# A change to a kernel

A Trainium2 kernel in raw Bass. Each change is traced through the code before it is run; then its result is given, and at the end why.

## The inputs

From the reference program:

~~~python
D_MODEL = 1024
BATCH = 1
SEQ = 128
DEPTH = 2
DEC_BATCH = 1
DEC_SEQ = 128
PAST_LEN = 128
GRID_W = 64
ROPE_BASE = 10000.0
NORM_EPS = 1e-6
QBLK = 128
GLA_HEADS = 4
GLA_DK = 32
GLA_DV = 64
GLA_GATE_RANK = 16
GLA_GATE_NORM = 16.0
GLA_CHUNK = 64
MLA_HEADS = 4
MLA_Q_RANK = 256
MLA_KV_RANK = 128
MLA_NOPE = 64
MLA_ROPE = 32
MLA_DV = 64
RET_HEADS = 4
RET_DK = 64
RET_DV = 64
RET_CHUNK = 64
GQA_HEADS = 4
GQA_KV_HEADS = 2
GQA_HD = 64
WINDOW = 128
WBLK = 128
MIX_W = GLA_HEADS * GLA_DV + MLA_HEADS * MLA_DV + RET_HEADS * RET_DV + GQA_HEADS * GQA_HD
IN_SPLITS = (
    GLA_HEADS * GLA_DK, GLA_HEADS * GLA_DK, GLA_HEADS * GLA_DV, GLA_HEADS * GLA_DV, GLA_GATE_RANK, GLA_GATE_RANK,
    MLA_Q_RANK, MLA_KV_RANK, MLA_ROPE,
    RET_HEADS * RET_DK, RET_HEADS * RET_DK, RET_HEADS * RET_DV, RET_HEADS * RET_DV,
    GQA_HEADS * GQA_HD, GQA_KV_HEADS * GQA_HD, GQA_KV_HEADS * GQA_HD,
)
IN_WIDTH = sum(IN_SPLITS)
D_FF = 2816
N_EXPERTS = 8
TOP_K = 2
~~~

The reference program's inputs, by name, type and shape:

~~~text
x_prompt: float32 [1, 128, 1024]
x_sample: float32 [1, 128, 1024]
state_gla: float32 [1, 2, 2, 4, 32, 64]
state_ret: float32 [1, 2, 2, 4, 64, 64]
cache_mla_ckv: float32 [1, 2, 128, 128]
cache_mla_krope: float32 [1, 2, 128, 32]
cache_gqa_k: float32 [1, 2, 2, 128, 64]
cache_gqa_v: float32 [1, 2, 2, 128, 64]
c: float32 [1, 1024]
c_ctx: float32 [1024]
norm1_g: float32 [2, 1024]
norm2_g: float32 [2, 1024]
final_norm_g: float32 [1024]
w_mod: float32 [2, 1024, 6144]
b_mod: float32 [2, 6144]
w_in: float32 [2, 1024, 2752]
w_out: float32 [2, 1024, 1024]
gla_gate_w: float32 [2, 2, 16, 128]
gla_gate_b: float32 [2, 2, 128]
mla_q_norm_g: float32 [2, 256]
mla_w_q_up: float32 [2, 256, 384]
mla_kv_norm_g: float32 [2, 128]
mla_w_kv_up: float32 [2, 128, 512]
ret_decay: float32 [2, 2, 4]
gqa_sink: float32 [2, 4]
ffn_w_gate: float32 [1, 1024, 2816]
ffn_w_up: float32 [1, 1024, 2816]
ffn_w_down: float32 [1, 2816, 1024]
moe_router: float32 [1, 1024, 8]
moe_w_gate: float32 [1, 8, 1024, 3584]
moe_w_up: float32 [1, 8, 1024, 3584]
moe_w_down: float32 [1, 8, 3584, 1024]
~~~

## The kernel

This version passes the check below. Parts that the changes do not touch are left out, as marked.

~~~python
from contextlib import ExitStack
import numpy as np
import concourse.bass as bass
from concourse import mybir
F32 = mybir.dt.float32
U32 = mybir.dt.uint32
I32 = mybir.dt.int32
ALU = mybir.AluOpType
ACT = mybir.ActivationFunctionType
AX = mybir.AxisListType.X
P = 128
NS = 2
# ... lines 13 to 15 left out
LEVELS = 7
# ... lines 17 to 37 left out
TILES = 3
CAP = 32 * TILES
FEW = 64
def constant_table():
# ... lines 42 to 49 left out
    for level in range(LEVELS):
        half = 64 >> level
# ... lines 52 to 65 left out
    put("iota", np.tile(t, (P, 1)))
    return out
def hybrid_step(nc, io):
    D = io["x_prompt"].shape[-1]
    L = io["w_in"].shape[0]
    KT = D // P
    D_FF = io["ffn_w_gate"].shape[-1]
    E, D_FFE = io["moe_w_gate"].shape[1], io["moe_w_gate"].shape[-1]
    H = 4
    HALF, QUARTER = D // 2, D // 4
# ... lines 76 to 89 left out
    for layer in range(L):
# ... lines 91 to 106 left out
    with ExitStack() as ctx:
        def sb(name, shape, dt=F32):
            return ctx.enter_context(nc.sbuf_tensor(name, shape, dt))
        def sem(name):
            return ctx.enter_context(nc.semaphore(name))
# ... lines 112 to 124 left out
        assert len(moe_at) == MOE_SLOTS and 2 * PAGE <= N_FIXED - CCOL["masks"][0] and 2 * PAGE + D <= NS * IN_WIDTH
        final_g = arena[:, at_proj + 2 * PAGE:at_proj + 2 * PAGE + D]
        x = sb("x", [P, NS, D])
        hT = sb("hT", [P, KT, NS * P])
        row = sb("row", [P, NS, D])
        mixed = sb("mixed", [P, 768])
        scratch = sb("scratch", [P, 5504])
        o_scratch = sb("o_scratch", [P, 4, 256])
# ... lines 133 to 137 left out
        ones32 = sb("ones32", [1, 32])
        pick = sb("pick", [P, NS, P])
        stat = sb("stat", [P, 160])
        half_neg = sb("half_neg", [P, 4])
# ... lines 142 to 161 left out
        moe_w = sb("moe_w", [P, NS, E + 1])
        moe_m = sb("moe_m", [P, NS, E + 1])
        moe_pos = sb("moe_pos", [P, NS, E + 1])
        moe_spill = sb("moe_spill", [P, NS, E])
# ... lines 166 to 171 stand in the diff
            v = buf[:, at:at + n]
            if len(shape) == 2:
                v = v.rearrange("p (a b) -> p a b", a=shape[0])
            if len(shape) == 3:
                v = v.rearrange("p (a b c) -> p a b c", a=shape[0], b=shape[1])
            return v
        def take(at, *shape):
            return cut(scratch, at, *shape)
# ... lines 180 to 185 left out
        o_sum = [cut(area, 4480, 256), cut(area, 4480, 256), o_scratch[:, 0, :], o_scratch[:, 2, :]]
        o_sq = [cut(area, 4736, 256), cut(area, 4736, 256), o_scratch[:, 1, :], o_scratch[:, 3, :]]
        o_e = [o_scratch[:, 0:2, :], o_scratch[:, 2:4, :]]
        o_ss = [stat[:, 64 + 8 * k:68 + 8 * k] for k in range(4)]
        o_rs = [stat[:, 68 + 8 * k:72 + 8 * k] for k in range(4)]
        r_qT = [take(3840, H, P), cut(area, 1664, H, P)]
        r_kT = [take(4352, H, P), cut(area, 2176, H, P)]
        r_att = [take(4864, H, P), cut(area, 2688, H, P)]
        r_kd = take(2048, 2, 256)
        rope_t = [row[:, 0, 256 * k:256 * k + 256] for k in range(4)]
        g_st = row[:, 1, 0:512].rearrange("p (d n) -> p d n", d=2)
        r_st = row[:, 1, 512:1024].rearrange("p (a n) -> p a n", a=2 * H)
        a_q = [take(0, H, 96), cut(area, 0, H, 96)]
        a_k = [take(384, 1, H, 96), cut(area, 384, 2, H, 96)]
        a_v = [take(768, 1, H, 64), cut(area, 1152, 2, H, 64)]
        a_qT = [take(1024, H, P), cut(area, 1664, H, P)]
        a_kT = [take(1536, 1, H, P), cut(area, 2176, 2, H, P)]
        a_p = [take(2048, H, P), cut(area, 3200, H, 256)]
        a_pT = [take(2560, 1, H, P), cut(area, 4224, 2, H, P)]
        m_q, m_ckv = [take(3072, 256), cut(area, 5248, 256)], [take(3328, P), cut(area, 5504, P)]
        m_qT = [take(3456, 3, P), cut(area, 5632, 4, P)]
        m_ss, m_vs, m_rs = stat[:, 96:100], stat[:, 100:104], stat[:, 104:108]
        def a_stat(s, k):
            return stat[:, 112 + 24 * s + 4 * k:116 + 24 * s + 4 * k]
        A_SHIFT, A_SUM, A_SINK, A_SINK_EXP, A_MAX, A_INV = range(6)
        f_sg, f_hid = take(0, 2, 256), take(512, 4, 256)
        t_logit, t_top, t_idx = take(4096, NS, 8), take(4112, NS, 8), take(4128, NS, 8)
        t_w, t_count = take(4144, NS, 8), take(4160, 8)
        f_y = take(0, NS, D)
        e_h = take(2048, KT, CAP)
        e_sg = take(2048 + KT * CAP, 3, P)
# ... lines 217 to 222 stand in the diff
        s_sg, s_hid = e_h.rearrange("p k n -> p (k n)")[:, 0:256], e_hid.rearrange("p a b c -> p (a b c)")[:, 0:256]
        def c(name):
            lo, hi = CCOL[name]
            return const[:, lo:hi]
# ... lines 227 to 231 left out
        ident = c("ident")
# ... lines 233 to 235 left out
        def last(v, n):
            return v.unsqueeze(2).to_broadcast([v.shape[0], v.shape[1], n])
        def mid(v, n):
            return v.unsqueeze(1).to_broadcast([v.shape[0], n, v.shape[1]])
        loaded = [sem(f"page_loaded_{i}") for i in range(MOE_SLOTS)]
        const_in, x_in, params_in, final_g_in = sem("const_in"), sem("x_in"), sem("params_in"), sem("final_g_in")
        const_set = sem("const_set")
# ... lines 243 to 278 left out
        h_back, h_rows_act, h_rows_dve, places_done = (sem("h_back"), sem("h_rows_act"), sem("h_rows_dve"),
                                                       sem("places_done"))
        sel_ready, sel_w_ready, sel_w_turned, sel_wT_ready, gather_done, gathered_act, gathered_dve = (
            sem("sel_ready"), sem("sel_w_ready"), sem("sel_w_turned"), sem("sel_wT_ready"), sem("gather_done"),
            sem("gathered_act"), sem("gathered_dve"))
        hid_turned, hidT_ready, y_copied_act, y_copied_dve, scatter_done, y_added = (
            sem("hid_turned"), sem("hidT_ready"), sem("y_copied_act"), sem("y_copied_dve"), sem("scatter_done"),
            sem("y_added"))
        spill_loaded = [sem("spill_loaded_0"), sem("spill_loaded_1")]
# ... lines 288 to 293 stand in the diff
        N_PARAMS = 12 + 2 * H + 1
        def slot_of(key):
            return page_at[key] % SLOTS
# ... lines 297 to 309 left out
        def run_view(at, block, step):
            base = run_sums[:, at:at + 1]
            return bass.AP(tensor=base.tensor, offset=base.offset, ap=[list(base.ap[0]), [block, P // block], *step])
        def spill_if_any(eng):
            return eng.If(eng.value_load(moe_most[:], min_val=0, max_val=NS * P) > CAP)
        def y_part(q, t):
            return ps[32 * q:32 * q + 32, t // 2, QUARTER * (t % 2):QUARTER * (t % 2) + QUARTER]
        def y_row_part(q, t):
            return e_y[32 * t:32 * t + 32, QUARTER * q:QUARTER * q + QUARTER]
# ... lines 319 to 322 left out
        def _(sp):
            def source(key):
                kind, layer, i, kt = key
                if kind == "mod_bias":
                    return io["b_mod"][layer:layer + 1, i * PAGE:(i + 1) * PAGE]
                if kind == "mod":
                    return io["w_mod"][layer, kt * P:(kt + 1) * P, i * PAGE:(i + 1) * PAGE]
# ... lines 330 to 348 left out
            def wait_used(key):
                kind, layer, i, kt = key
                if kind == "mod_bias":
                    sp.wait_ge(mod_bias_used, 3 * layer + i + 1)
                elif kind == "mod":
                    sp.wait_ge(mod_used, KT * (3 * layer + i) + kt + 1)
                elif kind == "w_in":
                    sp.wait_ge(w_in_used, IN_PAGES * layer + i + 1)
                elif kind == "w_out":
                    sp.wait_ge(w_out_used, (KT // 2) * layer + i + 1)
                elif kind == "down":
                    sp.wait_ge(down_done, FF * (i + 1))
                else:
                    sp.wait_ge(gu_done, FF * (i + 1))
            for n, key in enumerate(pages):
                if n >= SLOTS:
                    wait_used(pages[n - SLOTS])
                sp.dma_start(target(key), source(key)).then_inc(loaded[n % SLOTS], 16)
            gate_v = io["moe_w_gate"][0].rearrange("e (k p) n -> e p k n", p=P)
            up_v = io["moe_w_up"][0].rearrange("e (k p) n -> e p k n", p=P)
            down_v = io["moe_w_down"][0].rearrange("e (b p) n -> e p b n", p=P)
            def expert_source(e, kind, i):
                if kind == "down":
                    return down_v[bass.ds(e, 1), :, FF * i:FF * i + FF, :].rearrange("e p b n -> p (e b) n")
                w = gate_v if kind == "gate" else up_v
                return w[bass.ds(e, 1), :, :, 256 * i:256 * i + 256].rearrange("e p k n -> p (e k) n")
            def load_expert_page(e, j):
# ... lines 376 to 379 left out
                else:
                    w, half = (gate_v, up_v)[k % 2], slice(KT // 2 * (k // 2), KT // 2 * (k // 2 + 1))
                    dst, src = KT // 2, w[bass.ds(e, 1), :, half, 512 * u:512 * u + 512].rearrange("e p k n -> p (e k) n")
                sp.dma_start(arena[:, at:at + PAGE].rearrange("p (b n) -> p b n", b=dst), src)\
                    .then_inc(loaded[j % MOE_SLOTS], 16)
            def wait_expert_page_used(e, j):
                u = j // 6
                if j % 6 >= 4:
                    sp.wait_ge(down_done, e * UNITS + (DENSE_BLOCKS + u + 1))
                else:
                    sp.wait_ge(gu_done, e * MOE_TILES + (DENSE_BLOCKS + TILES * (u + 1)))
            for j in range(MOE_SLOTS):
                if j < SLOTS:
                    wait_used([pages[n] for n in range(j, n_pages, SLOTS)][-1])
                elif j == SLOTS:
                    sp.wait_ge(x_mixed, 2 * L - 1)
# ... lines 396 to 402 left out
                    load_expert_page(e + 1, j)
            for j in range(MOE_SLOTS, MOE_PAGES):
                wait_expert_page_used(E - 1, j - MOE_SLOTS)
# ... lines 406 to 412 stand in the diff
                    with sp.If(count > CAP):
                        for u in range(SPILL_UNITS):
                            sp.wait_ge(spill_down, e * SPILL_BLOCKS + max(1, 1 + FF * (u - 1)))
                            for k, kind in enumerate(("gate", "up", "down")):
                                at = PAGE * (3 * (u % 2) + k)
                                dst = arena[:, at:at + PAGE].rearrange("p (b n) -> p b n", b=2 if kind == "down" else KT)
                                sp.dma_start(dst, expert_source(e, kind, u)).then_inc(spill_loaded[u % 2], 16)
                    with sp.Else():
                        sp.wait_ge(spill_down, e * SPILL_BLOCKS + 1)
                        for half in range(2):
                            sp.sem_inc(spill_loaded[half], 16 * 3 * SPILL_UNITS // 2)
            for s, name in enumerate(("y_prompt", "y_sample")):
                sp.wait_ge(final_ready, s + 1)
                sp.dma_start(io[name][0], row[:, s, :]).then_inc(finished, 16)
            sp.wait_ge(finished, 32)
        @block.gpsimd
        def _(pool):
            g = nc.gpsimd
            steps = [0]
            def link(ins):
                steps[0] += 1
                ins.then_inc(pool_step, 1)
                pool.wait_ge(pool_step, steps[0])
            with nc.allow_non_contiguous_dma(reason="vectors of one number per partition"):
                pool.dma_start(cond_raw[:, 0, :], io["c_ctx"].rearrange("(k p) -> p k", p=P)).then_inc(cond_in, 16)
                pool.dma_start(cond_raw[:, 1, :], io["c"][0].rearrange("(k p) -> p k", p=P)).then_inc(cond_in, 16)
            table = CCOL["scan"][0]
            pool.dma_start(x[:, 0, :], io["x_prompt"][0]).then_inc(x_in, 16)
# ... lines 441 to 447 stand in the diff
                with nc.allow_non_contiguous_dma(reason="vectors of one number per partition"):
                    for k, name in enumerate(("norm1_g", "norm2_g")):
                        pool.dma_start(gT[:, k, :], io[name][layer].rearrange("(k p) -> p k", p=P)).then_inc(gains_in, 16)
                pool.dma_start(decay[:], io["ret_decay"][layer:layer + 1].rearrange("l d h -> l (d h)").to_broadcast([P, 2 * H]))\
                    .then_inc(gains_in, 16)
            def rstd(m):
                for s in range(NS):
                    pool.wait_ge(var_ready, NS * m + s + 1)
                    g.tensor_tensor(stat[:, 4 + s:5 + s], stat[:, 2 + s:3 + s], half_neg[:, 0:1],
# ... lines 457 to 477 left out
            def rope(v, n, d):
# ... lines 479 to 485 left out
                link(g.tensor_tensor(x1, ta, tb, ALU.subtract))
                return g.tensor_tensor(x2, tc, td, ALU.add)
# ... lines 488 to 492 left out
            for layer in range(L):
# ... lines 494 to 501 left out
                def o_power(k):
                    pool.wait_ge(o_var, k + 1)
                    g.tensor_tensor(o_rs[k % 4], o_ss[k % 4], half_neg[:], ALU.pow).then_inc(o_rstd, 1)
# ... lines 505 to 507 left out
                g.tensor_tensor(m_rs, m_vs, half_neg[:], ALU.pow).then_inc(m_rstd, 1)
# ... lines 509 to 526 left out
                rope(proj[:, 1, COL["aq"][0]:COL["ak"][1]].rearrange("p (h d) -> p h d", h=6), 6, 64).then_inc(roped, 1)
                store(io["new_cache_gqa_k"][0, layer].rearrange("h t d -> t h d"), heads(pj(0, "ak"), 2))
                store(io["new_cache_gqa_v"][0, layer].rearrange("h t d -> t h d"), heads(pj(0, "av"), 2))
                o_power(4 * layer + 2)
# ... lines 531 to 540 stand in the diff
        def _(pe):
            mm, turn = nc.tensor.matmul, nc.tensor.transpose
            def mod_steps(i, lo, hi):
                layer, third = i // 3, i % 3
                for step in range(lo, hi):
                    if step == 0:
                        if i:
                            pe.wait_ge(mod_kept, i)
                        key, left = ("mod_bias", layer, third, 0), ones32[:]
# ... lines 550 to 552 left out
                    for q in range(4):
                        right = page(key)[0:1, 512 * q:512 * q + 512] if step == 0 else page(key)[:, 512 * q:512 * q + 512]
                        ins = mm(ps[32 * q:32 * q + 32, 7, :], left, right, start=(step == 0), stop=(step == KT))
                    ins.then_inc(mod_used if step else mod_bias_used, 1)
            def mod_turn(i):
                pe.wait_ge(mod_rows, i + 1)
                for j in range(4):
                    ins = turn(ps[:, 7, P * j:P * j + P], mod_row[:, 0, P * j:P * j + P], ident)
                ins.then_inc(mod_turned, 1)
            def spread_gate(layer, g):
                if g:
                    pe.wait_ge(gate_kept, 2 * layer + 1)
                for half in range(2):
                    q = 2 * g + half
                    for s in range(NS):
                        ins = mm(ps[:, 2 * s + half, :], pick[32 * q:32 * q + 2, s, :], mod_row[32 * q:32 * q + 2, 1, :],
# ... lines 569 to 573 left out
            def norm_turn(m):
                for s in range(NS):
# ... lines 576 to 578 left out
                    for kt in range(KT):
                        ins = turn(ps[:, 2 * s + kt // 4, P * (kt % 4):P * (kt % 4) + P], row[:, s, P * kt:P * kt + P], ident)
# ... lines 581 to 847 left out
            def out_project(layer):
# ... lines 849 to 852 left out
                for i in range(KT // 2):
# ... lines 854 to 856 left out
                    for s in range(NS):
                        for half in range(2):
                            for k in range(2):
                                kt = 2 * i + k
# ... lines 861 to 896 left out
            def route():
# ... lines 898 to 900 left out
                for s in range(NS):
                    for kt in range(KT):
                        ins = mm(ps[:, 4, E * s:E * s + E], hT[:, kt, P * s:P * s + P], router[:, kt, :],
                                 start=(kt == 0), stop=(kt == KT - 1))
                ins.then_inc(logits_done, 1)
                for s in range(NS):
                    for kt in range(KT):
                        ins = turn(ps[:, 2 * s + kt // 4, P * (kt % 4):P * (kt % 4) + P], hT[:, kt, P * s:P * s + P], ident)
# ... lines 909 to 912 left out
                for o, terms in ((0, [(before, m0)]), (E, [(before, m1), (after, m0), (before, m0)]),
                                 (2 * E, [(after, m0), (before, m0), (after, m1), (before, m1)])):
                    for k, (tri, m) in enumerate(terms):
                        ins = mm(ps[:, 5, o:o + E], tri, m, start=(k == 0), stop=(k == len(terms) - 1))
                ins.then_inc(places_done, 1)
                pe.wait_ge(h_rows_act, 1)
                pe.wait_ge(h_rows_dve, 1)
                pe.wait_ge(sel_ready, 1)
                gather()
            def gather():
                for kt in range(KT):
                    for s in range(NS):
# ... lines 925 to 933 stand in the diff
                def wait_expert_page(e, j):
                    pe.wait_ge(loaded[j % MOE_SLOTS],
                               e * (16 * LOADS) + 16 * (loads_before_moe[j % MOE_SLOTS] + j // MOE_SLOTS + 1))
                def gate_up_pair(u, kt, g):
                    j, k = 6 * u + 2 * (kt // (KT // 2)), kt % (KT // 2)
# ... lines 939 to 941 left out
                def tile_gate_up(e, u, t, tiles):
                    i = TILES * u + t
                    pe.wait_ge(hid_ready, e * MOE_TILES + (DENSE_BLOCKS + i - 2))
                    for kt in range(KT):
                        for g in range(4):
                            ins = mm(ps[32 * g:32 * g + 32, 4 + i % 3, 0:256], e_h[:, kt, 32 * t:32 * t + 32],
                                     gate_up_pair(u, kt, g), start=(kt == 0), stop=(kt == KT - 1))
                    ins.then_inc(gu_done, steps_of(t, tiles))
                def turn_hidden(e, u, tiles):
                    pe.wait_ge(hid_ready, e * MOE_TILES + (DENSE_BLOCKS + TILES * (u + 1)))
                    for t in range(tiles):
                        ins = turn(ps[:, 7, P * t:P * t + P], e_hid[:, u % 2, t, :], ident)
                    ins.then_inc(hid_turned, 1)
                def unit_down(e, u, tiles):
# ... lines 956 to 958 left out
                    for g in range(4):
                        at = moe_at[(6 * u + 4 + g // 2) % MOE_SLOTS] + D * (g % 2)
                        first, final = u == 0 and g == 0, u == UNITS - 1 and g == 3
                        for t in range(tiles):
                            for q in range(4):
                                ins = mm(y_part(q, t), e_hidT[:, g, 32 * t:32 * t + 32],
# ... lines 965 to 968 left out
                def expert(e, tiles):
                    for u in range(UNITS):
                        for j in range(4):
                            wait_expert_page(e, 6 * u + j)
                        tile_gate_up(e, u, 0, tiles)
                        if u:
                            turn_hidden(e, u - 1, tiles)
# ... lines 976 to 999 stand in the diff
                    pe.wait_ge(gathered_act, e + 1)
                    pe.wait_ge(gathered_dve, e + 1)
# ... lines 1002 to 1014 stand in the diff
                    with pe.Fori(0, E) as e:
                        count = pe.value_load(moe_count[0:1, bass.ds(e, 1)], min_val=0, max_val=NS * P)
                        with pe.If(count > CAP):
# ... lines 1018 to 1024 left out
                                gate_up(arena[:, at:at + PAGE], arena[:, at + PAGE:at + 2 * PAGE], k, 4 + blk % 2, spill_gu)
                                pe.wait_ge(spill_hid, e * SPILL_BLOCKS + (blk + 2))
                                down(arena[:, at + 2 * PAGE:at + 3 * PAGE], k, s_hid, blk, SPILL_BLOCKS, spill_down)
                        with pe.Else():
# ... lines 1029 to 1035 stand in the diff
                    mod_steps(0, 0, KT + 1)
                    pe.wait_ge(const_in, 16)
                    mod_turn(0)
                norm_turn(2 * layer)
# ... lines 1040 to 1053 left out
        def _(act):
            a_ = nc.scalar
            steps = [0]
            def link(ins):
                steps[0] += 1
                ins.then_inc(act_step, 1)
                act.wait_ge(act_step, steps[0])
# ... lines 1061 to 1082 left out
            def norm_squares(m, between=None):
                for s in range(NS):
# ... lines 1085 to 1090 left out
                    a_.activation(row[:, s, :], x[:, s, :], ACT.Square, accum_out=stat[:, s:s + 1]).then_inc(sq_ready, 1)
# ... lines 1092 to 1187 left out
            for layer in range(L):
                norm_squares(2 * layer)
                if layer == 0:
                    act.wait_ge(const_set, 1)
# ... lines 1192 to 1202 left out
                for k in range(4):
                    a_.activation(ret_pow[:, k, :], lg[:, H * (k % 2):H * (k % 2) + H], ACT.Exp,
                                  scale=c("pos")[:, k:k + 1]).then_inc(ret_ready, 1)
# ... lines 1206 to 1219 left out
                else:
                    act.wait_ge(route_top, 1)
                    a_.activation(stat[:, 50:52], stat[:, 48:50], ACT.Exp).then_inc(route_exp, 1)
                    act.wait_ge(h_back, 1)
                    a_.copy(row[:, 0, :], ps[:, 0:2, :].rearrange("p b n -> p (b n)")).then_inc(h_rows_act, 1)
                    def keep_gathered():
                        a_.copy(e_h[:, 0:4, :], ps[:, 2, :].rearrange("p (k n) -> p k n", k=4)[:, :, 0:CAP])\
                            .then_inc(gathered_act, 1)
                    def expert(e, tiles):
                        for u in range(UNITS):
                            for t in range(tiles):
                                i = TILES * u + t
                                act.wait_ge(gu_done, e * MOE_TILES + (DENSE_BLOCKS + i + 1))
                                act.wait_ge(hid_ready, e * MOE_TILES + (DENSE_BLOCKS + i - 2))
                                a_.activation(e_sg[:, i % 3, :], ps[:, 4 + i % 3, 0:P], ACT.Silu)\
# ... lines 1235 to 1244 stand in the diff
                        ins.then_inc(y_copied_act, 1)
                    act.wait_ge(gather_done, 1)
                    keep_gathered()
                    act.wait_ge(y_kept, 1)
# ... lines 1249 to 1255 stand in the diff
                            count = act.value_load(moe_count[0:1, bass.ds(e, 1)], min_val=0, max_val=NS * P)
                            with act.If(count > CAP):
                                for blk in range(SPILL_BLOCKS):
                                    act.wait_ge(spill_gu, e * SPILL_BLOCKS + (blk + 2))
                                    act.wait_ge(spill_hid, e * SPILL_BLOCKS + (blk + 1))
                                    a_.activation(s_sg, ps[:, 4 + blk % 2, 0:256], ACT.Silu).then_inc(spill_silu, 1)
                            with act.Else():
                                act.wait_ge(spill_silu, e * SPILL_BLOCKS + 1)
                                act.sem_inc(spill_silu, SPILL_BLOCKS)
            norm_squares(2 * L)
        @block.vector
        def _(dve):
            v = nc.vector
            steps = [0]
            def link(ins):
                steps[0] += 1
                ins.then_inc(dve_step, 1)
                dve.wait_ge(dve_step, steps[0])
            def norm_rows(m):
                for s in range(NS):
                    dve.wait_ge(sq_ready, NS * m + s + 1)
                    v.tensor_scalar(stat[:, 2 + s:3 + s], stat[:, s:s + 1], 1.0 / D, EPS, ALU.mult, ALU.add)\
                        .then_inc(var_ready, 1)
                for s in range(NS):
                    dve.wait_ge(rstd_ready, NS * m + s + 1)
                    v.tensor_scalar(row[:, s, :], x[:, s, :], stat[:, 4 + s:5 + s], None, ALU.mult).then_inc(xn_ready, 1)
            def norm_spread(m):
                dve.wait_ge(xT_done, NS * m + 1)
                w = m % 2
                for kt in range(KT):
                    ins = v.tensor_scalar(hT[:, kt, 0:P], ps[:, kt // 4, P * (kt % 4):P * (kt % 4) + P],
                                          scale_A[:, w, kt, 0:1], mod_T[:, 2 * w, kt, 0:1], ALU.mult, ALU.add)
# ... lines 1288 to 1293 left out
            def o_variance(k):
                dve.wait_ge(o_sq_ready, k + 1)
                link(v.tensor_reduce(o_ss[k % 4], heads(o_sq[k % 4], H), AX, ALU.add))
                v.tensor_scalar(o_ss[k % 4], o_ss[k % 4], 1.0 / 64, EPS, ALU.mult, ALU.add).then_inc(o_var, 1)
# ... lines 1298 to 1307 left out
            def gla_spans(layer, s):
                dve.wait_ge(runs_kept, NS * layer + s + 1)
                for level in range(LEVELS):
                    half = 64 >> level
# ... lines 1312 to 1328 left out
            def gla_pick(layer, s, r):
# ... lines 1330 to 1333 left out
                for j in range(4):
                    level = 4 * r + j
                    mask = masks[:, level, :] if level < LEVELS else ident
# ... lines 1337 to 1343 left out
            def mixers_one(layer):
# ... lines 1345 to 1354 left out
                v.scalar_tensor_tensor(g_la, ps[:, 5:7, 0:256], 0.0, g_abs, ALU.min, ALU.subtract).then_inc(la_ready, 1)
# ... lines 1356 to 1360 left out
                v.tensor_scalar(variances[:, 1, :], sums[:, 1, :], 1.0 / 128, EPS, ALU.mult, ALU.add).then_inc(m_var, 1)
# ... lines 1362 to 1389 left out
            def ret_keep_out(layer, s):
# ... lines 1391 to 1394 left out
                else:
# ... lines 1396 to 1398 left out
                    v.tensor_tensor(out, out, tmp, ALU.add).then_inc(o_kept, 1)
# ... lines 1400 to 1422 left out
            def attention_max(layer, s, kind):
# ... lines 1424 to 1431 left out
                else:
                    link(v.scalar_tensor_tensor(top, top, scale, sink[:], ALU.mult, ALU.max))
                    v.tensor_scalar(shift, top, -1.0, None, ALU.mult)
                    v.tensor_tensor(a_stat(s, A_SINK), sink[:], top, ALU.subtract).then_inc(a_shift, 1)
# ... lines 1436 to 1442 left out
            def attention_keep(layer, s, kind):
                kt = (2, 6)[kind]
# ... lines 1445 to 1492 left out
            for layer in range(L):
# ... lines 1494 to 1508 left out
                v.scalar_tensor_tensor(lg[:], decay[:], 0.0, lg_abs[:], ALU.min, ALU.subtract).then_inc(ret_lg, 1)
# ... lines 1510 to 1550 left out
                else:
                    dve.wait_ge(logits_done, 1)
                    link(v.tensor_copy(t_logit.rearrange("p s e -> p (s e)"), ps[:, 4, 0:NS * E]))
                    for s in range(NS):
                        link(v.max(t_top[:, s, :], t_logit[:, s, :]))
                        link(v.max_index(route_i[:, s, :], t_top[:, s, :], t_logit[:, s, :]))
                    link(v.tensor_copy(t_idx, route_i[:]))
                    v.tensor_tensor(stat[:, 48:50], t_top[:, :, 1], t_top[:, :, 0], ALU.subtract).then_inc(route_top, 1)
                    dve.wait_ge(route_exp, 1)
                    link(v.tensor_scalar(stat[:, 52:54], stat[:, 50:52], 1.0, None, ALU.add))
                    link(v.reciprocal(stat[:, 52:54], stat[:, 52:54]))
                    link(v.tensor_tensor(stat[:, 54:56], stat[:, 50:52], stat[:, 52:54], ALU.mult))
                    link(v.memset(moe_m[:], 0.0))
                    link(v.memset(moe_w[:], 0.0))
                    iota = c("iota")
                    for s in range(NS):
                        first, second = t_idx[:, s, 0:1], t_idx[:, s, 1:2]
                        link(v.tensor_scalar(moe_m[:, s, 0:E], iota[:, 0:E], first, None, ALU.is_equal))
                        link(v.tensor_scalar(t_w[:, s, :], iota[:, 0:E], second, None, ALU.is_equal))
                        link(v.tensor_scalar(moe_w[:, s, 0:E], moe_m[:, s, 0:E], stat[:, 52 + s:53 + s], None, ALU.mult))
                        link(v.scalar_tensor_tensor(moe_w[:, s, 0:E], t_w[:, s, :], stat[:, 54 + s:55 + s], moe_w[:, s, 0:E],
                                                    ALU.mult, ALU.add))
                    v.tensor_tensor(moe_m[:, :, 0:E], moe_m[:, :, 0:E], t_w, ALU.add).then_inc(route_ready, 1)
                    dve.wait_ge(h_back, 1)
                    v.tensor_copy(row[:, 1, :], ps[:, 2:4, :].rearrange("p b n -> p (b n)")).then_inc(h_rows_dve, 1)
                    dve.wait_ge(places_done, 1)
                    link(v.memset(moe_pos[:], 0.0))
                    link(v.tensor_scalar(moe_pos[:, :, 0:E], ps[:, 5, 0:NS * E].rearrange("p (s e) -> p s e", s=NS),
                                         GLA_GATE_NORM, None, ALU.mult))
                    link(v.tensor_tensor(moe_pos[:, 1, 0:E], moe_pos[:, 1, 0:E], moe_m[:, 0, 0:E], ALU.add))
                    link(v.scalar_tensor_tensor(moe_spill[:], moe_pos[:, :, 0:E], float(CAP), moe_w[:, :, 0:E], ALU.is_ge, ALU.mult))
                    link(v.scalar_tensor_tensor(moe_pos[:], moe_pos[:], 1.0, moe_m[:], ALU.add, ALU.mult))
                    link(v.tensor_scalar(moe_pos[:], moe_pos[:], -1.0, None, ALU.add))
                    link(v.scalar_tensor_tensor(t_count, ps[:, 5, 2 * E:3 * E], GLA_GATE_NORM, moe_m[:, 0, 0:E],
                                                ALU.mult, ALU.add))
                    link(v.tensor_tensor(moe_count[:], t_count[0:1, :], moe_m[0:1, 1, 0:E], ALU.add))
                    link(v.tensor_tensor(t_count[0:1, :], t_count[0:1, :], moe_m[0:1, 1, 0:E], ALU.add))
                    link(v.tensor_reduce(stat[0:1, 61:62], t_count[0:1, :], AX, ALU.max))
                    link(v.tensor_tensor(moe_most[:], stat[0:1, 61:62], moe_m[0:1, 0, E:E + 1], ALU.add))
                    def select(e):
                        for s in range(NS):
                            ins = v.tensor_scalar(sel[:, s, :], iota[:, 0:CAP], moe_pos[:, s, bass.ds(e, 1)], None,
                                                  ALU.is_equal)
                        ins.then_inc(sel_ready, 1)
                    def keep_gathered():
                        v.tensor_copy(e_h[:, 4:8, :], ps[:, 3, :].rearrange("p (k n) -> p k n", k=4)[:, :, 0:CAP])\
                            .then_inc(gathered_dve, 1)
                    def expert(e, tiles):
                        for u in range(UNITS):
                            for t in range(tiles):
                                i = TILES * u + t
# ... lines 1602 to 1646 stand in the diff
                        with dve.Fori(0, E) as e:
                            count = dve.value_load(moe_count[0:1, bass.ds(e, 1)], min_val=0, max_val=NS * P)
                            with dve.If(count > CAP):
                                for blk in range(SPILL_BLOCKS):
# ... lines 1651 to 1655 left out
                                for s in range(NS):
                                    v.scalar_tensor_tensor(f_y[:, s, :], ps[:, 2 * s:2 * s + 2, :].rearrange("p b n -> p (b n)"),
                                                           moe_spill[:, s, bass.ds(e, 1)], f_y[:, s, :], ALU.mult, ALU.add)\
                                        .then_inc(spill_y, 1)
                            with dve.Else():
                                dve.wait_ge(spill_hid, e * SPILL_BLOCKS + 1)
                                dve.wait_ge(spill_y, e * 2 + 1)
                                dve.sem_inc(spill_hid, SPILL_BLOCKS)
                                dve.sem_inc(spill_y, 2)
                        dve.wait_ge(spill_y, 2 * E + 1)
                    dve.wait_ge(gate_kept, 2 * layer + 2)
                    add_to_x(f_y.rearrange("p s n -> p (s n)"), 1, 2 * layer + 2)
            dve.wait_ge(final_g_in, 16)
            for s in range(NS):
                dve.wait_ge(sq_ready, 2 * NS * L + s + 1)
                v.tensor_scalar(stat[:, 2 + s:3 + s], stat[:, s:s + 1], 1.0 / D, EPS, ALU.mult, ALU.add).then_inc(var_ready, 1)
            for s in range(NS):
                dve.wait_ge(rstd_ready, 2 * NS * L + s + 1)
                v.scalar_tensor_tensor(row[:, s, :], x[:, s, :], stat[:, 4 + s:5 + s], final_g, ALU.mult, ALU.mult)\
# ... lines 1675 to 1677 left out
def kernel(**inputs):
# ... lines 1679 to 1681 left out
    arrays, io = {}, {}
    for name, a in list(inputs.items()) + [("constants", constant_table())]:
        a = np.ascontiguousarray(a)
        arrays[f"in_{name}"] = a
        io[name] = nc.dram_tensor(f"in_{name}", a.shape, mybir.dt.from_np(a.dtype), kind="ExternalInput").ap()
    b, t, d = inputs["x_prompt"].shape
    depth = inputs["w_in"].shape[0]
    shapes = dict(
        y_prompt=(b, t, d), y_sample=inputs["x_sample"].shape,
        new_state_gla=(b,) + inputs["state_gla"].shape[1:], new_state_ret=(b,) + inputs["state_ret"].shape[1:],
        new_cache_mla_ckv=(b, depth, t, inputs["cache_mla_ckv"].shape[-1]),
        new_cache_mla_krope=(b, depth, t, inputs["cache_mla_krope"].shape[-1]),
        new_cache_gqa_k=(b, depth, inputs["cache_gqa_k"].shape[2], t, inputs["cache_gqa_k"].shape[-1]),
# ... lines 1695 to 1700 stand in the diff
~~~

## The check

Each version is built for the chip and then run in the instruction-level simulator with its race detector on. The run must end, and the outputs must be finite and agree with the reference within bounds. A version can fail by a data race, a semaphore race, a deadlock, NaN or inf, wrong values, a read of memory that it has not written, or a refusal by the build. The simulator fills memory that was never written with NaN and refuses most reads of bytes that still belong to an earlier tile.

## Change 1, to the kernel above

~~~diff
--- before.py
+++ after.py
@@ -166,6 +166,9 @@
         moe_count = sb("moe_count", [1, E], I32)
         moe_most = sb("moe_most", [1, 1], I32)
         route_i = sb("route_i", [P, NS, 8], U32)
+        slot_f = sb("slot_f", [P, 4, 4])
+        slot_w = sb("slot_w", [P, 4], I32)
+        slot_r = sb("slot_r", [P, 4], I32)
         ps = ctx.enter_context(nc.psum_tensor("ps", [P, 8, 512], F32))
         def cut(buf, at, *shape):
             n = int(np.prod(shape))
@@ -217,6 +220,9 @@
         e_hid = take(2048 + KT * CAP + 384, 2, TILES, P)
         e_hidT = take(2048 + KT * CAP + 384 + 768, 4, CAP)
         e_y = take(2048 + KT * CAP + 384 + 768 + 384, D)
+        e_rows = o_scratch[0:CAP].rearrange("p a n -> p (a n)")
+        slot_in, slot_out = (io[name].rearrange("(r d) -> r d", d=D) for name in ("slot_in", "slot_out"))
+        NO_SLOT = E * CAP
         sel = mixed[:, 0:NS * P].rearrange("p (s n) -> p s n", s=NS)[:, :, 0:CAP]
         sel_w = mixed[:, 256:256 + NS * P].rearrange("p (s n) -> p s n", s=NS)
         sel_wT = mixed[:, 512:512 + NS * P].rearrange("p (s n) -> p s n", s=NS)
@@ -288,6 +294,9 @@
         spill_gu, spill_silu, spill_hid, spill_down, spill_y = (sem("spill_gu"), sem("spill_silu"), sem("spill_hid"),
                                                                 sem("spill_down"), sem("spill_y"))
         stored = sem("stored")
+        slots_zeroed, slots_ready, slots_in, rows_in, y_stored, y_back, y_joined = (
+            sem("slots_zeroed"), sem("slots_ready"), sem("slots_in"), sem("rows_in"), sem("y_stored"), sem("y_back"),
+            sem("y_joined"))
         final_ready, finished = sem("final_ready"), sem("finished")
         dve_step, act_step, pool_step = sem("dve_step"), sem("act_step"), sem("pool_step")
         stores_per_layer = 2 * H + 1 + 4
@@ -406,7 +415,7 @@
                 load_expert_page(E - 1, j)
             sp.wait_ge(gu_done, DENSE_BLOCKS + E * MOE_TILES)
             sp.wait_ge(down_done, DENSE_BLOCKS + E * UNITS)
-            sp.wait_ge(y_added, 2 * E + 3)
+            sp.wait_ge(y_added, 2)
             with spill_if_any(sp):
                 with sp.Fori(0, E) as e:
                     count = sp.value_load(moe_count[0:1, bass.ds(e, 1)], min_val=0, max_val=NS * P)
@@ -441,7 +450,7 @@
             pool.dma_start(x[:, 1, :], io["x_sample"][0]).then_inc(x_in, 16)
             pool.dma_start(const[:, 0:table], io["constants"][:, 0:table]).then_inc(const_in, 16)
             for k, (dst, value) in enumerate([(mod_row[:], 0.0), (s0_gla[:], 0.0), (w_lr[:], 0.0), (lrT[32:33, :, :], 1.0),
-                                              (half_neg[:], -0.5), (ones32[:], 1.0)]):
+                                              (half_neg[:], -0.5), (ones32[:], 1.0), (mixed[:], 0.0)]):
                 g.memset(dst, value).then_inc(const_set, 1)
                 pool.wait_ge(const_set, k + 1)
             def load_gains(layer):
@@ -531,10 +540,39 @@
                 o_power(4 * layer + 3)
                 pool.wait_ge(r_state_kept, layer + 1)
                 store(io["new_state_ret"][0, layer].rearrange("d h k v -> k (d h) v"), r_st[0:64, :, :])
+                if layer == 0:
+                    for j in range(E):
+                        pool.dma_start(io["slot_in"][j * CAP * D:(j + 1) * CAP * D].rearrange("(p n) -> p n", p=P), mixed[:])\
+                            .then_inc(slots_zeroed, 16)
+                    pool.dma_start(slot_out[NO_SLOT:NO_SLOT + 1, 0:768], mixed[0:1, :]).then_inc(slots_zeroed, 16)
+                    pool.dma_start(slot_out[NO_SLOT:NO_SLOT + 1, 768:D], mixed[0:1, 0:D - 768]).then_inc(slots_zeroed, 16)
                 rstd(2 * layer + 1)
             pool.wait_ge(x_mixed, 2 * L - 1)
             pool.dma_start(final_g, io["final_norm_g"].rearrange("(a d) -> a d", a=1).to_broadcast([P, D]))\
                 .then_inc(final_g_in, 16)
+            pool.wait_ge(slots_zeroed, 16 * (E + 2))
+            pool.wait_ge(slots_ready, 1)
+            pool.wait_ge(h_rows_act, 1)
+            pool.wait_ge(h_rows_dve, 1)
+            for s in range(NS):
+                for k in range(2):
+                    g.indirect_dma_start(slot_in, bass.IndirectOffsetOnAxis(ap=slot_w[:, 2 * s + k:2 * s + k + 1].bitcast(U32), axis=0),
+                                         row[:, s, :], None).then_inc(slots_in, 16)
+            pool.wait_ge(slots_in, 64)
+            for e in range(1, E):
+                if e > 1:
+                    pool.wait_ge(gather_done, e)
+                pool.dma_start(e_rows, slot_in[e * CAP:(e + 1) * CAP, :]).then_inc(rows_in, 16)
+                pool.wait_ge(y_copied_act, e + 1)
+                pool.wait_ge(y_copied_dve, e + 1)
+                pool.dma_start(slot_out[(e - 1) * CAP:e * CAP, :], e_y[0:CAP, :]).then_inc(y_stored, 16)
+            pool.wait_ge(y_stored, 16 * (E - 1))
+            pool.wait_ge(gather_done, 1)
+            for s in range(NS):
+                for k, to in enumerate((f_y, row)):
+                    g.indirect_dma_start(to[:, s, :], None, slot_out,
+                                         bass.IndirectOffsetOnAxis(ap=slot_r[:, 2 * s + k:2 * s + k + 1].bitcast(U32), axis=0))\
+                        .then_inc(y_back, 16)
             rstd(2 * L)
             pool.wait_ge(stored, 16 * stores_per_layer * L)
         @block.tensor
@@ -925,9 +963,15 @@
                         ins = mm(ps[:, 2 + kt // 4, P * (kt % 4):P * (kt % 4) + CAP], row[:, s, P * kt:P * kt + P],
                                  sel[:, s, :], start=(s == 0), stop=(s == NS - 1))
                 ins.then_inc(gather_done, 1)
+            def gather_turn(e):
+                pe.wait_ge(rows_in, 16 * e)
+                for kt in range(KT):
+                    ins = turn(ps[:, 2 + kt // 4, P * (kt % 4):P * (kt % 4) + CAP], e_rows[:, P * kt:P * kt + P],
+                               ident[0:CAP, 0:CAP])
+                ins.then_inc(gather_done, 1)
             def scatter(s):
                 for half in range(2):
-                    ins = mm(ps[:, 2 + half, :], sel_wT[:, s, :], e_y[:, HALF * half:HALF * half + HALF],
+                    ins = mm(ps[:, 2 + 2 * s + half, :], sel_wT[:, s, :], e_y[:, HALF * half:HALF * half + HALF],
                              start=True, stop=True)
                 ins.then_inc(scatter_done, 1)
             def experts():
@@ -976,24 +1020,18 @@
                         else:
                             pe.wait_ge(y_copied_act, e + 1)
                             pe.wait_ge(y_copied_dve, e + 1)
-                            scatter(0)
                         tile_gate_up(e, u, 1, tiles)
                         if u:
                             unit_down(e, u - 1, tiles)
-                        else:
-                            pe.wait_ge(y_added, e * 2 + 2)
-                            scatter(1)
                         for t in range(2, tiles):
                             tile_gate_up(e, u, t, tiles)
-                        if u == 3:
-                            pe.wait_ge(sel_w_ready, e + 1)
-                            pe.wait_ge(y_added, e * 2 + 3)
+                        if u == 3 and e == E - 1:
+                            pe.wait_ge(sel_w_ready, 1)
                             for s in range(NS):
                                 ins = turn(ps[:, 2, P * s:P * s + P], sel_w[:, s, :], ident)
                             ins.then_inc(sel_w_turned, 1)
-                    pe.wait_ge(sel_ready, e + 2)
-                    pe.wait_ge(sel_wT_ready, e + 2)
-                    gather()
+                    if e + 1 < E:
+                        gather_turn(e + 1)
                     turn_hidden(e, UNITS - 1, tiles)
                     unit_down(e, UNITS - 1, tiles)
                 for e in range(E):
@@ -1002,13 +1040,11 @@
                     expert(e, TILES)
                 pe.wait_ge(y_copied_act, E + 1)
                 pe.wait_ge(y_copied_dve, E + 1)
-                pe.wait_ge(gathered_act, E + 1)
-                pe.wait_ge(gathered_dve, E + 1)
+                pe.wait_ge(sel_wT_ready, 1)
                 scatter(0)
-                pe.wait_ge(y_added, 2 * E + 2)
                 scatter(1)
             def spill():
-                pe.wait_ge(y_added, 2 * E + 3)
+                pe.wait_ge(y_added, 2)
                 with spill_if_any(pe):
                     pe.sem_inc(spill_down, 1)
                     pe.sem_inc(spill_gu, 1)
@@ -1029,7 +1065,7 @@
                             pe.wait_ge(spill_down, e * SPILL_BLOCKS + 1)
                             pe.sem_inc(spill_gu, SPILL_BLOCKS)
                             pe.sem_inc(spill_down, SPILL_BLOCKS)
-            pe.wait_ge(const_set, 6)
+            pe.wait_ge(const_set, 7)
             pe.wait_ge(cond_ready, 1)
             for layer in range(L):
                 if layer == 0:
@@ -1235,10 +1271,13 @@
                                     .then_inc(silu_ready, steps_of(t, tiles))
                                 if t == 0 and u:
                                     keep_hidden_turned(e * UNITS + u, tiles)
-                        act.wait_ge(gather_done, e + 2)
-                        keep_gathered()
+                        if e + 1 < E:
+                            act.wait_ge(gather_done, e + 2)
+                            keep_gathered()
                         keep_hidden_turned(e * UNITS + UNITS, tiles)
                         act.wait_ge(down_done, e * UNITS + (DENSE_BLOCKS + UNITS))
+                        if e:
+                            act.wait_ge(y_stored, 16 * e)
                         for t in range(tiles):
                             for q in range(2):
                                 ins = a_.copy(y_row_part(q, t), y_part(q, t))
@@ -1249,7 +1288,7 @@
                     act.sem_inc(y_copied_act, 1)
                     for e in range(E):
                         expert(e, TILES)
-                    act.wait_ge(y_added, 2 * E + 3)
+                    act.wait_ge(y_added, 2)
                     with spill_if_any(act):
                         act.sem_inc(spill_silu, 1)
                         with act.Fori(0, E) as e:
@@ -1602,45 +1641,72 @@
                                 dve.wait_ge(silu_ready, e * MOE_TILES + (DENSE_BLOCKS + i + 1))
                                 v.tensor_tensor(e_hid[:, u % 2, t, :], e_sg[:, i % 3, :], ps[:, 4 + i % 3, P:2 * P], ALU.mult)\
                                     .then_inc(hid_ready, steps_of(t, tiles))
-                                if u == 0 and t < NS:
-                                    dve.wait_ge(scatter_done, e * 2 + (t + 1))
-                                    dve.wait_ge(y_added, e * 2 + (t + 1))
-                                    v.tensor_tensor(f_y[:, t, :], ps[:, 2:4, :].rearrange("p b n -> p (b n)"), f_y[:, t, :],
-                                                    ALU.add).then_inc(y_added, 1)
-                            if u == 1:
+                            if e == 0 and u == 0:
+                                find_slots()
+                            if e == E - 1 and u == 1:
                                 for s in range(NS):
                                     ins = v.tensor_scalar(sel_w[:, s, :], iota[:, 0:P], moe_pos[:, s, e:e + 1],
                                                           moe_w[:, s, e:e + 1], ALU.is_equal, ALU.mult)
                                 ins.then_inc(sel_w_ready, 1)
-                            if u == 4:
-                                dve.wait_ge(sel_w_turned, e + 1)
+                            if e == E - 1 and 2 <= u < 6:
+                                join_slots((u - 2) // 2, (u - 2) % 2)
+                            if e == E - 1 and u == 4:
+                                dve.wait_ge(sel_w_turned, 1)
                                 v.tensor_copy(sel_wT, ps[:, 2, 0:NS * P].rearrange("p (s n) -> p s n", s=NS))\
                                     .then_inc(sel_wT_ready, 1)
-                                select(e + 1)
-                        dve.wait_ge(gather_done, e + 2)
-                        keep_gathered()
+                        if e + 1 < E:
+                            dve.wait_ge(gather_done, e + 2)
+                            keep_gathered()
                         dve.wait_ge(down_done, e * UNITS + (DENSE_BLOCKS + UNITS))
+                        if e:
+                            dve.wait_ge(y_stored, 16 * e)
                         for t in range(tiles):
                             for q in range(2, 4):
                                 ins = v.tensor_copy(y_row_part(q, t), y_part(q, t))
                         ins.then_inc(y_copied_dve, 1)
+                    def find_slots():
+                        raw, flag, other, mask = (slot_f[:, k, :] for k in range(4))
+                        for s in range(NS):
+                            for k in range(2):
+                                link(v.scalar_tensor_tensor(t_w[:, s, :], iota[:, 0:E], t_idx[:, s, k:k + 1], moe_pos[:, s, 0:E],
+                                                            ALU.is_equal, ALU.mult))
+                                link(v.tensor_reduce(raw[:, 2 * s + k:2 * s + k + 1], t_w[:, s, :], AX, ALU.add))
+                        link(v.tensor_scalar(flag, raw, float(CAP), None, ALU.is_ge))
+                        link(v.scalar_tensor_tensor(raw.rearrange("p (s k) -> p s k", s=NS), t_idx[:, :, 0:2], float(CAP),
+                                                    raw.rearrange("p (s k) -> p s k", s=NS), ALU.mult, ALU.add))
+                        link(v.tensor_scalar(other, iota[:, 0:4], float(P), c("pos")[:, 1:2], ALU.mult, ALU.add))
+                        link(v.scalar_tensor_tensor(other, other, float(NO_SLOT), raw, ALU.add, ALU.subtract))
+                        link(v.tensor_tensor(other, other, flag, ALU.mult))
+                        v.tensor_tensor(slot_w[:], raw, other, ALU.add).then_inc(slots_ready, 1)
+                        link(v.tensor_scalar(mask.rearrange("p (s k) -> p s k", s=NS), t_idx[:, :, 0:2], float(E - 1), None,
+                                             ALU.is_equal))
+                        link(v.tensor_tensor(mask, mask, flag, ALU.max))
+                        link(v.tensor_scalar(other, raw, -1.0, float(NO_SLOT), ALU.mult, ALU.add))
+                        link(v.tensor_tensor(other, other, mask, ALU.mult))
+                        link(v.tensor_tensor(slot_r[:], raw, other, ALU.add))
+                    def join_slots(s, k):
+                        dve.wait_ge(y_back, 64)
+                        if k == 0:
+                            v.tensor_scalar(f_y[:, s, :], f_y[:, s, :], stat[:, 52 + s:53 + s], None, ALU.mult).then_inc(y_joined, 1)
+                        else:
+                            dve.wait_ge(y_joined, 2 * s + 1)
+                            v.scalar_tensor_tensor(f_y[:, s, :], row[:, s, :], stat[:, 54 + s:55 + s], f_y[:, s, :],
+                                                   ALU.mult, ALU.add).then_inc(y_joined, 1)
+                    dve.wait_ge(slots_zeroed, 16 * (E + 2))
                     select(0)
-                    link(v.memset(sel_wT, 0.0))
-                    v.memset(f_y, 0.0).then_inc(y_added, 1)
                     dve.wait_ge(gather_done, 1)
                     keep_gathered()
                     link(v.memset(e_y, 0.0))
                     v.memset(stat[:, 60:61], 0.0).then_inc(y_kept, 1)
                     dve.sem_inc(y_copied_dve, 1)
-                    dve.sem_inc(sel_wT_ready, 1)
                     for e in range(E):
                         expert(e, TILES)
                     for s in range(NS):
-                        dve.wait_ge(scatter_done, 2 * E + s + 1)
-                        dve.wait_ge(y_added, 2 * E + s + 1)
-                        v.tensor_tensor(f_y[:, s, :], ps[:, 2:4, :].rearrange("p b n -> p (b n)"), f_y[:, s, :],
+                        dve.wait_ge(scatter_done, s + 1)
+                        dve.wait_ge(y_joined, 4)
+                        v.tensor_tensor(f_y[:, s, :], ps[:, 2 + 2 * s:4 + 2 * s, :].rearrange("p b n -> p (b n)"), f_y[:, s, :],
                                         ALU.add).then_inc(y_added, 1)
-                    dve.wait_ge(y_added, 2 * E + 3)
+                    dve.wait_ge(y_added, 2)
                     with spill_if_any(dve):
                         dve.sem_inc(spill_hid, 1)
                         dve.sem_inc(spill_y, 1)
@@ -1695,6 +1761,9 @@
         new_cache_gqa_v=(b, depth, inputs["cache_gqa_v"].shape[2], t, inputs["cache_gqa_v"].shape[-1]))
     for name in _OUTS:
         io[name] = nc.dram_tensor(f"out_{name}", shapes[name], F32, kind="ExternalOutput").ap()
+    slots = depth and inputs["moe_w_gate"].shape[1] * CAP
+    io["slot_in"] = nc.dram_tensor("slot_in", ((slots + 4 * P) * d,), F32, kind="Internal").ap()
+    io["slot_out"] = nc.dram_tensor("slot_out", ((slots + 1) * d,), F32, kind="Internal").ap()
     hybrid_step(nc, io)
     r = run(nc, [arrays], core_ids=[0])
     return tuple(r.results[0][f"out_{name}"] for name in _OUTS)
~~~

### Trace

1. Inventory, in diff order.
- New SBUF `slot_f` [128,4,4], `slot_w` and `slot_r` [128,4] int32: 96 bytes per partition in all.
- `e_rows` is a 96-partition view of `o_scratch`. `slot_in` and `slot_out` are DRAM row views. `NO_SLOT` = 8*96 = 768.
- Seven new semaphores are added. SP now waits `y_added` for 2 instead of 2E+3.
- Pool zeroes `mixed` (`const_set` reaches 7), sends it to `slot_in` and to row 768 of `slot_out`, scatters tokens, loads `e_rows` per expert, stores `e_y`, and gathers into `f_y` and `row`.
- PE: `gather_turn` into banks 2 and 3; `scatter` moves to banks 2+2s; the per-expert scatter goes; `sel_w` is turned only for expert 7.
- ACT and DVE: no gather after expert 7; `y_stored` waits before `e_y` is rewritten.
- DVE: `find_slots` in expert 0, unit 0; `join_slots` in expert 7, units 2 to 5; the `f_y` and `sel_wT` memsets go.
- Two Internal DRAM tensors of 1280 and 769 rows.

2. Zeroing. One expert is 96*1024 = 98304 numbers = 128*768, exactly `mixed`. Ten DMAs each add 16, giving 160 = `16 * (E + 2)`. Does `select(0)` overwrite `mixed` while it is still being sent? `dve.wait_ge(slots_zeroed, 16 * (E + 2))` stands before it and asks for the full total. Other writers of `mixed` in the mixers would be in lines left out. The last memset is waited by `pool.wait_ge(const_set, k + 1)` with k = 6.

3. Token scatter. Four indirect DMAs read `row` and use `slot_w`. Pool waits `slots_ready`, `h_rows_act` and `h_rows_dve`, so both rows and the indices exist. A token kept in expert j at place p goes to 96j+p. A spilled token goes to 768+128*(2s+k)+`c("pos")[:,1:2]`; that column is filled in lines left out. The zeroing total is waited first. `slots_in` reaching 64 means all four have finished, because the Trainium skill's page on DMA says only the full increment shows landed data. The later loads from `slot_in` are therefore ordered.

4. Row loads. e=1: the load brings `rows_in` to 16, and `gather_turn(1)` waits 16. e=2: the load waits `gather_done` >= 2, which is `gather_turn(1)`. e=7: it waits 7, and PE waits 112. One load is in flight at a time, so no partial counts mix. Banks 2 and 3 are rewritten only after `gathered_act`/`gathered_dve` >= e+1 at the head of expert e.

5. Stores of `e_y`. Trip e=1 waits `y_copied_*` >= 2, one preset plus expert 0, then stores rows 0 to 95. Expert 1's copies wait `y_stored` >= 16. The last trip stores expert 6 after `y_copied_*` >= 8. Expert 7's copies wait 112, the sum of seven stores. That closes the reuse of `e_y`.

6. Could the Pool wait for expert 7 while expert 7 waits for Pool? The gathers back need `y_stored` 112 and `gather_done` 1, neither of which needs expert 7. `join_slots` in expert 7 can be met. `find_slots` is reached in expert 0 without Pool, and `gather_turn(1)` is at that expert's end, so no cycle shows.

7. Final scatter. s=0 uses banks 2 and 3, s=1 banks 4 and 5. Banks 4 and 5 held gate/up tiles; the last `turn_hidden` waited for all `hid_ready` of the expert, so DVE had read them. Bank 2 held the turned `sel_w`, and PE waits `sel_wT_ready` >= 1, set by the DVE copy out of it. Final additions wait `y_joined` 4, and `y_added` ends at 2, matching the new waits.

8. Now `find_slots` and the scratch it reads late. It uses `t_idx` = `take(4128, NS, 8)`, columns 4128 to 4143, and `t_w` = `take(4144, NS, 8)`, columns 4144 to 4159. Previously their last visible use was in routing. What else is cut from these columns?
- `e_h`: 2048 + 8*96 = 2816.
- `e_sg`: 2816 + 3*128 = 3200.
- `e_hid`: 3200 + 2*3*128 = 3968.
- `e_hidT = take(2048 + KT * CAP + 384 + 768, 4, CAP)`: 3968 to 4351.
- `e_y`: 4352 to 5375.
So `e_hidT` contains both `t_idx` and `t_w`. Block g=1 is columns 4064 to 4159 and ends exactly with `t_w`.

9. When is `e_hidT` first written? ACT runs `if t == 0 and u: keep_hidden_turned(e * UNITS + u, tiles)`, first at e=0, u=1, t=0. Its body is left out, but PE's `unit_down` reads `e_hidT[:, g, 32 * t:32 * t + 32]` for g 0 to 3 and t 0 to 2, so the turned data must fill all 384 columns. DVE's expert loop, printed in full, has no copy into `e_hidT`, so the printed writer is ACT.

10. Does anything put that write behind `find_slots`? DVE order in expert 0, unit 0: three products with `hid_ready`, then `if e == 0 and u == 0: find_slots()`. PE's `turn_hidden(0, 0)` waits `hid_ready` >= DENSE_BLOCKS+3, which the third product meets before `find_slots` starts. PE's `tile_gate_up(0, 1, 0)` needs only DENSE_BLOCKS+1. ACT's Silu for i=3 waits `gu_done` DENSE_BLOCKS+4 and `hid_ready` DENSE_BLOCKS+1. None of these follows an instruction of `find_slots`. `slots_ready` is waited by Pool alone, and `dve_step` is DVE's own.

11. Could the left-out waits of `keep_hidden_turned` close it? Existing signals DVE gives after `find_slots` begin with `hid_ready` DENSE_BLOCKS+4 for i=3. A wait for that value there would be stronger than the turn needs; PE's `hid_turned` does not imply it. New semaphores appear in the diff, and none is waited on in ACT at this place. No printed line orders it.

12. Lengths. `find_slots` begins with eight linked DVE operations over `t_idx`/`t_w`, then reads `t_idx` again for `raw`, and again for `mask` after `slots_ready`. Meanwhile PE needs one gate/up tile and three transposes. The Trainium skill's architecture overview says engines run in parallel and synchronize only through semaphores. ACT can store fp32 hidden values over `t_idx` while DVE reads it, and over `t_w` while DVE writes it. Slow loading of unit 1 pages may separate them in time, but supplies no order.

13. Remaining: `slot_r` is written before DVE's later signals, so Pool's use is ordered. `row` is overwritten only after `slots_in` 64 and `gather_done` 1. Operand types for the new DVE operations look ordinary.

14. Ranking: the unordered overlap of `e_hidT` with `t_idx`/`t_w` comes in expert 0, on every input, before any gathered value can be wrong. Overwritten indices would be a consequence. The forecast is a data race in SBUF between ACT and DVE.

Verdict before the run: it fails with a data race (chance of passing: 8 in 100).

### Result

The version failed with a data race.

~~~text
RaceCondition: Single-core race (core 0)
WRITE(scratch) without proper synchronization with prior op READ(scratch) which is DVE instruction #472, but this WRITE is only synchronized with DVE instructions through #471.
Prior Instruction I-15480 : DVE TensorScalarPtr out=[dt.float32@scratch_set+4144:[[5504, 128], [1, 8]]] in=[dt.float32@arena_set+19428:[[33252, 128], [1, 8]], dt.float32@scratch_set+4128:[[5504, 128], [1, 1]], dt.float32@moe_pos_set:[[18, 128], [1, 8]]] op0=AluOpType.is_equal reverse0=False op1=AluOpType.mult reverse1=False apply_transpose=False is_tensor_scalar_addr=False is_scalar_tensor_tensor=True is_tensor_tensor_scan=False negate_second_output=False  update:S[dve_step]++1
Current Instruction I-13738 : ACT TensorCopy wait:S[hid_turned]>=1 out=[dt.float32@scratch_set+3968:[[5504, 128], [32, 3], [96, 4], [1, 32]]] in=[dt.float32@ps_set+3584:[[4096, 128], [1, 384]]]  update:S[hidT_ready]++1
~~~

## Trying a fix

Steps 8 to 10 found it: `scratch_set+4128` and `+4144` are `t_idx` and `t_w`; ACT's `+3968` write, 384 columns, is `e_hidT`, synchronized only through DVE #471, not #472. Running `find_slots()` before expert 0 puts its accesses ahead of `hid_ready`, without new columns.

~~~diff
--- before.py
+++ after.py
@@ -1642,6 +1642,4 @@
                                 v.tensor_tensor(e_hid[:, u % 2, t, :], e_sg[:, i % 3, :], ps[:, 4 + i % 3, P:2 * P], ALU.mult)\
                                     .then_inc(hid_ready, steps_of(t, tiles))
-                            if e == 0 and u == 0:
-                                find_slots()
                             if e == E - 1 and u == 1:
                                 for s in range(NS):
@@ -1700,4 +1698,5 @@
                     v.memset(stat[:, 60:61], 0.0).then_inc(y_kept, 1)
                     dve.sem_inc(y_copied_dve, 1)
+                    find_slots()
                     for e in range(E):
                         expert(e, TILES)
~~~

Every access to `t_idx` and `t_w` is linked, so DVE sees it finish before expert 0's `hid_ready`; PE's turn and ACT's `e_hidT` write follow that signal. `find_slots` needs nothing from expert 0, no count changes and Pool's `slot_r` use stays behind `y_copied_dve`. The remaining risk is a later fault in the DRAM exchange, `join_slots` or the spill rows, which the first race hid; a pass is likelier than not. Chance of passing: 72 in 100.

The patched version passed the check.

The run confirms that the new order removes the race and that no second fault stops this check; the patched version was not run on a chip. The patch cures the fault. It gives up the place of `find_slots()` inside expert 0: the first products now follow it on DVE. Another remedy, not run, keeps that place and puts a wait at ACT's `if t == 0 and u:` on a new signal raised after the `mask` read. "Every access to `t_idx` and `t_w` is linked" holds inside `find_slots`; routing's addition into `moe_m` reads `t_w` and raises `route_ready` instead.

## Why change 1 failed

The rule: a write into shared scratch must be ordered after the last use, read or write, of the bytes that it overlaps. Before the change the last visible uses of `t_idx` and `t_w` preceded expert 0 on the DVE queue, so `hid_ready` covered them.

A chip is exposed too: the Trainium skill's architecture overview says engines run in parallel and synchronize only through semaphores. Whether timing would make it happen is not run.

The trace in hindsight. The forecast was right, and steps 8 to 10, which decided it, hold. Steps 9 to 11 rested on the left-out body of `keep_hidden_turned`; the message shows ACT's copy with a wait on `hid_turned` and synchronized with DVE only through #471. Step 6 is wrong that `find_slots` is reached "without Pool": DVE waits before `select(0)` for `slots_zeroed`, which Pool's DMAs raise. Pool issues them in layer 0, so no cycle follows. The trace named no second fault, and the patched version shows none in this check. It did not remark that `slot_out` rows 672 to 767 go unwritten before the gathers back; the patched version leaves them so and passes, since `mask` sends expert 7's indices in `slot_r` to `NO_SLOT`.

To carry over. When a change uses scratch views later than before, add up every other view cut from the same buffer and check that the first write to an overlapping one is ordered after the new last use.
